# A change to a kernel

A Trainium2 kernel in raw Bass. Each change is traced through the code before it is run; then its result is given, and at the end why.

## The inputs

From the reference program:

~~~python
D_MODEL = 1024
BATCH = 1
SEQ = 512
DEPTH = 2
GRID_W = 64
CTX_LEN = 256
BRANCH = 256
MIX_WIDTH = 4 * BRANCH
CONV_K = 3
ATT_HEADS = 4
ATT_KV_HEADS = 2
HEAD_DIM = 64
ROPE_THETA = 10000.0
Q_BLOCK = 128
HG_HEADS = 4
HG_DK = BRANCH // HG_HEADS
HG_DV = BRANCH // HG_HEADS
HG_CHUNK = 64
FN_GROUPS = 4
FN_DIM = BRANCH // FN_GROUPS
EPS = 1e-6
IN_SPLITS = (256, 256, 256, 256,
             256, 128, 128, 256,
             256, 256, 256, 256, 256,
             256, 256)
IN_COLS = 3584
DEPTH_2 = 1
MEM_LEN = 256
ATTN_HEADS = 8
ATTN_KV_HEADS = 2
ATTN_HEAD_DIM = 64
ATTN_GROUP = ATTN_HEADS // ATTN_KV_HEADS
WINDOW = 128
ATTN_BLOCK = 128
DN_HEADS = 4
DN_HEAD_K = 128
DN_HEAD_V = 128
DN_CONV = 5
DN_CHUNK = 64
N_DIRS = 2
CROSS_HEADS = 4
CROSS_HEAD_DIM = D_MODEL // CROSS_HEADS
D_FF = -(-8 * D_MODEL // (3 * 256)) * 256
ATTN_WIDTH = ATTN_HEADS * ATTN_HEAD_DIM
DN_WIDTH = DN_HEADS * DN_HEAD_V
MIX_WIDTH_2 = ATTN_WIDTH + DN_WIDTH
_drawn_inputs = setup_inputs
def setup_inputs(seed=0):
    out = dict(first_inputs(seed))
    for name, value in second_inputs(seed + 1).items():
        if name != "x":
            out[name + "_2"] = value
    return out
def setup_inputs(seed=0):
    import zlib
    import numpy as np
    out = dict(_drawn_inputs(seed))
    spreads = {}
    factors = {'ctx': 6.41,
     'q_norm_g': 8.0,
     'k_norm_g': 8.0,
     'hgrn_lb': 4.22,
     'hgrn_norm_g': 2.711,
     'g_dn_out_2': 4.08,
     'attn_sink_2': 41.129,
     'g_mix_post_2': 3.407,
     'g_cross_pre_2': 4.478,
     'g_mem_2': 2.889,
     'g_cross_post_2': 12.92,
     'g_ffn_pre_2': 10.842,
     'g_ffn_post_2': 22.671}
    for name, (base, spread) in spreads.items():
        noise = np.random.default_rng([zlib.crc32(name.encode()), seed]).standard_normal(out[name].shape)
        drawn = base * np.exp(spread * noise) if base else spread * noise
        out[name] = __import__('jax').numpy.asarray(drawn.astype(out[name].dtype))
    for name, factor in factors.items():
        out[name] = (out[name] * factor).astype(out[name].dtype)
    return out
~~~

## The kernel

This version passes the check below. Parts that the changes do not touch are left out, as marked.

~~~python
from contextlib import ExitStack
import numpy as np
import concourse.bass as bass
from concourse import mybir
F32 = mybir.dt.float32
F32R = mybir.dt.float32r
I32 = mybir.dt.int32
ALU = mybir.AluOpType
ACT = mybir.ActivationFunctionType
AX = mybir.AxisListType
P = 128
D = 1024
# ... lines 13 to 15 left out
CH = 128
NCH, NLAT = TOK // CH, LAT // CH
EPS = 1e-6
DEPTH = 2
HD = 64
# ... lines 21 to 23 left out
SQ = 32
# ... lines 25 to 53 left out
def split_plan():
    stages = [("proj0", NPROJ, KT), ("out0", KT, KT), ("proj1", NPROJ, KT), ("out1", KT, KT), ("ab_2", 1, KT), ("proj_2", 22, KT),
              ("out_2", KT, KT), ("cq", KT, KT), ("co", KT, KT), ("gu", 44, KT), ("down", 3 * KT, 22)]
    chunks, chunk_at, tile_at, c, t = {}, {}, {}, 0, 0
# ... lines 58 to 61 left out
SPLIT_CHUNKS, SPLIT_AT, TILE_AT = split_plan()
# ... lines 63 to 92 left out
def build(nc, tokens, mem, positions, weights, const_d, const2_d, par_d, out):
    with ExitStack() as ctx:
        def sb(name, shape, dt=F32):
            return ctx.enter_context(nc.sbuf_tensor(name, shape, dt))
        def sem(name):
            return ctx.enter_context(nc.semaphore(name))
# ... lines 99 to 111 left out
        h, xn, proj, ring, const, work, scratch, state, qe_2, conv_tmp = bufs.values()
# ... lines 113 to 118 left out
        wide_ps = ctx.enter_context(nc.psum_tensor("wide_ps", [P, 2, 1024], F32))
# ... lines 120 to 138 left out
        HALF = [slice(0, HD), slice(HD, P)]
# ... lines 140 to 151 left out
        dve_chain, act_chain, pool_chain = sem("dve_chain"), sem("act_chain"), sem("pool_chain")
# ... lines 153 to 176 left out
        w_lead_ready, w_split = sem("w_lead_ready"), sem("w_split")
# ... lines 178 to 247 left out
        ROWS_BEHIND = {0: 4, 1: 5, 2: 6, 3: 7, 5: KT, 7: KT + 1}
        def lead_tile(k):
            return conv_tmp[:, :] if k == 2 else work[:, k, :]
# ... lines 251 to 257 stand in the diff
        flat = proj[:, :, :].rearrange("p n t -> p (n t)")
        spot = [0]
        def place(n):
# ... lines 261 to 270 left out
        more_2 = place(2 * LAT)
        o_dn = place(4 * LAT).rearrange("p (h t) -> p h t", h=4)
        def w_home(stage, n):
            if stage == "proj0" and n < 2:
                return flat[:, 8 * TOK + CHUNK * n:8 * TOK + CHUNK * (n + 1)]
            return ring[:, where(stage, n) % RING, :]
        def w_lead(m):
            if m == LAST_LEAD:
                return work_flat[:, 3 * TOK:3 * TOK + CHUNK]
            if m not in LEAD_SPOTS:
                return scratch[:, CHUNK * (m % 2):CHUNK * (m % 2 + 1)]
            if LEAD_SPOTS[m][0] == "out_2":
                return xn[:, CHUNK * LEAD_SPOTS[m][1]:CHUNK * (LEAD_SPOTS[m][1] + 1)]
            spot_at = {"proj0": 4 * TOK, "proj1": 4 * TOK, "ab_2": 22 * LAT + N_CONST2 + 2 * KT * CTX + 4 * LAT, "cq": 22 * LAT + N_CONST2 + 2 * KT * CTX,
                       "gu": 22 * LAT + N_CONST2 + 2 * KT * CTX}[LEAD_SPOTS[m][0]] + CHUNK * LEAD_SPOTS[m][1]
            return flat[:, spot_at:spot_at + CHUNK]
        def w_used(stage, v):
            return v.rearrange("p (k n) -> p k n", k=KT)[:, :, 0:32] if stage == "ab_2" else v
        FOUR_BANKS = ("cq", "gu")
# ... lines 290 to 315 left out
        g_tok, g_end, beta, g_neg, g_exp, s_decay = (
# ... lines 317 to 323 left out
        dn_lower = lambda u: by_head(xn_flat[:, 512 * u:512 * u + 512])
# ... lines 325 to 327 left out
        dn_inv_t = lambda p: (tri_straight if p % 2 else tri_across)[:, 512 * p:512 * p + 512]
        SQUARE = [slice(SQ * g, SQ * g + SQ) for g in range(P // SQ)]
        tri_pack = o_flat[:, 0:1024].rearrange("p (m c) -> p m c", c=SQ)
# ... lines 331 to 351 left out
        def dn_bank(n):
            ps = (wide_ps[:, 0, :], wide_ps[:, 1, :], pair_ps[:, :], duo_ps[:, :])[n // 2]
            return ps[:, 512 * (n % 2):512 * (n % 2) + 512]
        key_bank = lambda n: dn_bank(2 + 2 * (n % 2))[:, 0:CTX]
        def by_head2(v, s):
            return v.rearrange("p (e h t) -> p e h t", e=2, h=4)[:, s % 2]
        DN_CHUNKS = [0, 3, 1, 2]
        MIDDLE = (1, 2)
        DN_GROWN = [sum(2 - (c in (0, NLAT - 1)) for c in DN_CHUNKS[0:n + 1]) for n in range(NLAT)]
        def dn_unit(d, s):
            return 4 * (s // 2) + 2 * d + s % 2
        def chunk_at(d, s):
            return s if d == 0 else NLAT - 1 - s
# ... lines 365 to 370 left out
        CROSS = [(hd, c) for hd in range(4) for c in range(NLAT)]
# ... lines 372 to 382 left out
            sem(n) for n in ("w_s", "w_max", "w_exp", "w_p", "w_pt_ps", "w_pt", "w_o_ps", "w_out"))
        gate_step = sem("gate_step")
        G_TURNED, G_SUM, G_LOGS, G_DECAY, G_CUM_PS, G_CUM, G_EXP, G_DONE = 1, 2, 5, 6, 7, 9, 10, 11
# ... lines 386 to 397 stand in the diff
        do_sq, do_ss, do_rt, do_out = (sem(n) for n in ("do_sq", "do_ss", "do_rt", "do_out"))
        c_s, c_max, c_exp, c_p, c_pt_ps, c_pt, c_o_ps, c_out = (
            sem(n) for n in ("c_s", "c_max", "c_exp", "c_p", "c_pt_ps", "c_pt", "c_o_ps", "c_out"))
# ... lines 401 to 403 left out
        def _(sp):
            sp.dma_start(par[:, :], par_d).then_inc(par_landed, 16)
            lead = 4 * RING
            for c in range(lead):
# ... lines 408 to 412 left out
                if c in (5, 6):
                    sp.dma_start(w_home("proj0", c - 5), weights[where("proj0", c - 5)]).then_inc(first_landed[c - 5], 16)
# ... lines 415 to 433 left out
        def _(pool):
            def link(ins):
                pool_count[0] += 1
                ins.then_inc(pool_chain, 1)
# ... lines 438 to 500 left out
            pool.wait_ge(w_split, SPLIT_AT["proj_2"] + 1)
            split_weights("proj_2", range(1, 22))
            for n, c in enumerate(DN_CHUNKS):
                q = tile_2[:, DQ2:DQ2 + 4, c * CH:(c + 1) * CH]
                pool.wait_ge(dn_kq_ps, n + 1)
                for d in range(2):
                    if c == chunk_at(d, 0):
                        continue
                    pool.wait_ge(dn_grown, DN_GROWN[n] - (1 - d if c in MIDDLE else 0))
# ... lines 510 to 522 stand in the diff
                    u, c = dn_unit(d, s), chunk_at(d, s)
                    lo, hi = HALF
                    factor = beta[hi, c, 4 * d:4 * d + 4].unsqueeze(2).broadcast_to([HD, 4, HD])
                    link(pool.memset(dn_lower(u)[HALF[1 - d], :, HALF[d]], 0.0))
                    pool.tensor_tensor(dn_lower(u)[hi, :, hi], by_head2(dn_inv_t(u // 2), s)[hi], factor, ALU.mult).then_inc(dn_r, 1)
# ... lines 528 to 532 left out
            split_weights("out_2", range(2))
            split_weights("out_2", range(2, KT))
            split_weights("cq")
# ... lines 536 to 543 left out
        def _(act):
            act_count = [0]
            def link(ins):
                act_count[0] += 1
                ins.then_inc(act_chain, 1)
# ... lines 549 to 557 left out
            def inverse_root(dst, src, scale, done):
                logs_and_exps()
                link(act.activation(dst, src, ACT.Ln, bias=eps[:, 0:1], scale=scale))
                act.activation(dst, dst, ACT.Exp, scale=-0.5).then_inc(done, 1)
# ... lines 562 to 579 left out
            def modulation_row(n):
# ... lines 581 to 584 left out
                act.activation(mod_row_sb(n), mod_row_ps(ly, b), ACT.Copy).then_inc(mod_row, 1)
            def evacuate(stage, tile, chunks, w, dst, func=ACT.Copy, rows=P, bank=None, at=0):
                g = EVAC[stage] + tile
                if stage == "proj0" and tile < 2:
# ... lines 589 to 593 left out
            def weight_leads(stage, n, count=1):
                for i in range(n, n + count):
                    c, m = where(stage, i), SPLIT_AT[stage] + i
                    if stage == "proj0" and i < 2:
                        act.wait_ge(first_landed[i], 16)
                    else:
                        act.wait_ge(landed[c % RING], 16 * (c // RING + 1))
                    last = m - 2
                    while last in LEAD_SPOTS:
                        last -= 2
                    if m not in LEAD_SPOTS and m != LAST_LEAD and last >= 0:
                        act.wait_ge(chunk_used, SPLIT_STREAM[last] + 1)
                    act.activation(as_r(w_used(stage, w_lead(m))), w_used(stage, w_home(stage, i)), ACT.Copy).then_inc(w_lead_ready, 1)
            def leads_after(stage, tile, following=None):
                n = SPLIT_CHUNKS[stage]
                step = 3 if stage == "down" else 1
                for i in range(step * tile + 2, step * tile + 2 + step):
                    if i < n:
                        weight_leads(stage, i)
                    elif following:
                        weight_leads(following, i - n)
            def modulate(ly):
                for k in range(KT):
                    act.wait_ge(mod_ready, (2 * (k + 1), 2 * KT + 2)[ly])
                    act.wait_ge(scaled, 8 * ly + k + 1)
                    for s, (a, b) in enumerate(pieces(TOK)):
                        act.activation(xn_t[:, k, a:b], xn_t[:, k, a:b], ACT.Identity, bias=mod[:, ly, k, s:s + 1],
                                       scale=mod_scale[:, ly, k, s:s + 1]).then_inc(xn_ready, 1)
                    if k % 2:
                        act.wait_ge(xn_ready, 16 * ly + 2 * k + 2)
                        act.activation(as_r(lead_tile(k)), xn_t[:, k, :], ACT.Copy).then_inc(mod_lead, 1)
                    if ly == 0 and k in ROWS_BEHIND:
                        modulation_row(ROWS_BEHIND[k])
            def lower_bounds():
                act.wait_ge(lb_ready, 1)
                act.activation(lb, lb_e, other(ACT.Sigmoid)).then_inc(lb_ready, 1)
                act.activation(lb_rest, lb_e, other(ACT.Sigmoid), scale=-1.0).then_inc(lb_ready, 1)
            def gates(ly, j, d):
                f, k, one = hg_f(d), hg_k(j, d), slice(2 * d + j, 2 * d + j + 1)
                ins = act.activation(f, k, other(ACT.Sigmoid))
                if ly == 0:
                    act.activation(k, k, ACT.Sigmoid, scale=-1.0).then_inc(hg_gate, 1)
# ... lines 636 to 639 left out
                act.activation(k, k, ACT.Copy, scale=lb_rest[:, one]).then_inc(hg_gate, 1)
            def keys_by_token(ly, j, d):
                u = 4 * ly + 2 * j + d
                act.wait_ge(hg_kt_ps, u + 1)
                act.activation(k_tok(d), update_ps(d)[:, 0:TOK].rearrange("p (c f) -> p c f", c=NCH), ACT.Copy).then_inc(hg_kt, 1)
# ... lines 645 to 668 left out
            def query_key_leads(ly):
                act.wait_ge(qk_ready, 6 * ly + 3)
                act.wait_ge(hg_out, 2 * ly + 1)
                for t, w in qk_tiles(ly):
                    act.activation(as_r(qk_home(t)[:, 0:w]), proj[:, t, 0:w], ACT.Copy).then_inc(qk_lead, 1)
            def values_by_token(ly, j):
# ... lines 675 to 677 left out
                act.activation(hg_v, duo_ps[:, 0:TOK].rearrange("p (c f) -> p c f", c=NCH), ACT.Copy).then_inc(vt_ready, 1)
# ... lines 679 to 717 left out
            def attention(ly):
                act.wait_ge(vt_ps, 3 * ly + 3)
                act.activation(v_tok, pair_ps[:, 0:TOK].rearrange("p (c f) -> p c f", c=NCH), ACT.Copy).then_inc(vt_ready, 1)
# ... lines 721 to 729 left out
            def turned_copy(p, q):
# ... lines 731 to 734 left out
                act.activation(pair_probs_t(p)[:, 512 * q:512 * q + 512], turn_bank(g), ACT.Copy).then_inc(at_pt, 1)
            def fourier_copy(ly, g):
                act.wait_ge(ft_a_ps, FT_GROUP0[ly] + g + 1)
                act.activation(ft_buf[:, 2 * g:2 * g + 2, :], ft_group_bank(g).rearrange("p (t f) -> p t f", t=2), ACT.Copy).then_inc(ft_a, 1)
            def fourier_sines(ly, s, j):
                h = ft_half(s)
                act.wait_ge(ft_y_ps, 4 * ly + 2 * s + j + 1)
                act.activation(ft_sines(s, j), ft_bank(s, j)[:, h + 1:2 * h], ACT.Copy).then_inc(ft_sine, 1)
            def output(ly):
                act.wait_ge(mod_ready, 2 * KT + 3)
                for n in range(KT):
# ... lines 746 to 762 left out
                    for s, (a, b) in enumerate(pieces(w)):
                        ins = act.activation(resid[:, n % 2, a:b], wide_ps[:, g % 2, a:b], ACT.Copy,
                                             scale=mod[:, ly, 2 * KT + n, s:s + 1])
                        if b == w:
                            ins.then_inc(evacuated, 1)
# ... lines 768 to 828 left out
            def norm_leads(n, tiles=range(KT)):
                for k in tiles:
                    act.wait_ge(scaled, 8 * n + k + 1)
                    act.activation(as_r(lead_tile(k)[:, 0:LAT]), y_2[:, k, :], ACT.Copy).then_inc(norm_lead, 1)
# ... lines 833 to 837 left out
            def memory_values(n):
                act.wait_ge(chunk_used, PLAN["cv"] + 2 * n + 2)
                act.activation(val_c[:, :, 2 * n * P:2 * (n + 1) * P],
                               wide_ps[:, (EVAC["cv"] + n) % 2, :].rearrange("p (t n) -> p t n", t=2)[:, :, 0:2 * P],
                               ACT.Copy).then_inc(evacuated, 1)
# ... lines 843 to 854 left out
            def first_gate_steps():
                act.wait_ge(gate_step, G_SUM)
                logs_and_exps()
                act.activation(beta, ab[:, :, 8:16], ACT.Exp, scale=-1.0).then_inc(gate_step, 1)
# ... lines 859 to 864 left out
            for t in range(22):
# ... lines 866 to 869 left out
                if t == CUM_TILE + 1:
                    act.wait_ge(gate_step, G_CUM)
                    logs_and_exps()
                    act.activation(g_exp, g_neg, ACT.Exp, scale=-1.0).then_inc(gate_step, 1)
# ... lines 874 to 892 left out
            act.activation(v_tok[:, 0:NLAT, :], duo_ps[:, 0:LAT].rearrange("p (c f) -> p c f", c=NLAT), ACT.Copy).then_inc(v2_ready, 1)
            def window_transposed(n):
# ... lines 895 to 898 left out
                act.activation(probs_t(n)[:, 0:2 * (b - a)].rearrange("p (r t) -> p r t", r=2), win_turned[:, :, 0:b - a],
                               ACT.Copy).then_inc(w_pt, 1)
            for n in range(len(WIN) + 2):
# ... lines 902 to 907 left out
                for r in range(2):
                    p = probs(n)[:, r * (b - a):(r + 1) * (b - a)]
# ... lines 910 to 920 stand in the diff
                    last = CH - 1 if d == 0 else 0
                    e, ps = dn_e(n, d), by_head(dn_bank(d))
                    act.wait_ge(dn_g_ps, 2 * n + d + 1)
                    if n >= 2:
                        act.wait_ge(dn_x, 2 * n + d - 3)
                    for hd in range(4):
                        ins = act.activation(e[:, hd, :], ps[:, hd, :], ACT.Abs, bias=g_neg[:, c, 4 * d + hd:4 * d + hd + 1])
                    ins.then_inc(act_chain, 1)
                    act_count[0] += 1
                    done = act_count[0]
                    if c != chunk_at(d, 0):
                        if d and n >= 2:
                            act.wait_ge(dn_qg, DN_GROWN[n - 2])
                        act.activation(q_grow(0, c) if d == 0 else dn_grow(n), ps, ACT.Exp).then_inc(dn_grown, 1)
                    act.activation(s_decay[:, c, 4 * d:4 * d + 4], ps[:, :, last], ACT.Exp).then_inc(dn_g_used, 1)
                    act.wait_ge(act_chain, done)
                    act.activation(e, e, ACT.Exp, scale=-1.0).then_inc(dn_e_ready, 1)
# ... lines 938 to 946 stand in the diff
                if n == 1:
                    act.wait_ge(dn_x, 2 * NLAT)
                    act.wait_ge(dn_qg, DN_GROWN[NLAT - 1])
# ... lines 950 to 956 stand in the diff
            act.wait_ge(chunk_used, PLAN["cv_late"] + 2)
            act.activation(val_c[:, :, 6 * P:8 * P], dn_bank(7).rearrange("p (t n) -> p t n", t=2), ACT.Copy).then_inc(evacuated, 1)
# ... lines 959 to 964 stand in the diff
                        act.wait_ge(dn_v_end, 2 * s + d + 1)
                    else:
                        act.wait_ge(dn_v_ps, 2 * s + d + 1)
                    if s:
                        act.wait_ge(dn_o_ps, 2 * s + d - 1)
# ... lines 970 to 975 stand in the diff
                    if n >= 2:
                        act.wait_ge(do_ss, n - 1)
                    act.activation(sq[:, n % 2, 0:LAT], o_dn[:, n, :], ACT.Square).then_inc(do_sq, 1)
                if n:
                    m = n - 1
                    act.wait_ge(do_ss, m + 1)
                    if m >= 2:
                        act.wait_ge(do_out, m - 1)
# ... lines 984 to 990 stand in the diff
            def gained_leads(n, gain, before, stage):
                weight_leads(stage, 2)
                for k in range(KT):
                    act.wait_ge(x_ready, before + k + 1)
                    act.activation(as_r(lead_tile(k)[:, 0:LAT]), x_2[:, k, :], ACT.Copy, scale=prm[gain][:, k:k + 1]).then_inc(norm_lead, 1)
                    square(n, k, x_2[:, k, :], LAT)
                mean_root(n, LAT)
            closed("out_2", N_MIX_POST, 1, "cq")
            gained_leads(N_CROSS_PRE, "g_cross_pre", 0, "cq")
            for t in range(1, KT):
                leads_after("cq", t, "co")
            for m in range(len(CROSS) + 2):
                if m >= 2:
# ... lines 1004 to 1006 left out
                    act.activation(probs_t(m - 2)[:, 0:CTX], twin(m - 2)[:, 0:CTX], ACT.Copy).then_inc(c_pt, 1)
                if m < len(CROSS):
# ... lines 1009 to 1012 left out
                    act.activation(probs(m)[:, 0:CTX], quad(m)[:, 0:CTX], ACT.Exp, bias=neg_max2[:, one],
                                   scale=256 ** -0.5, accum_out=row_sum2[:, one]).then_inc(c_exp, 1)
            closed("co", N_CROSS_POST, 1, "gu")
            gained_leads(N_FFN_PRE, "g_ffn_pre", KT, "gu")
            for t in range(44):
                if t:
                    leads_after("gu", t, "down")
                if t % 2 == 0:
                    act.wait_ge(evacuated, EVAC["gu"] + t + 1)
# ... lines 1022 to 1030 left out
            for i, (a, b) in enumerate(TOKEN_HALVES):
                act.wait_ge(last_half, i + 1)
                act.activation(y_2[:, KT - 1, a:b], wide_ps[:, g % 2, 512 * i:512 * i + b - a], ACT.Copy).then_inc(evacuated, 1)
# ... lines 1034 to 1040 left out
        def _(dve):
            dve_count = [0]
            def link(ins):
                dve_count[0] += 1
                ins.then_inc(dve_chain, 1)
# ... lines 1046 to 1086 left out
            def level(ly, j, l):
                w, b = width(ly, HQ[0]), 1 << l
                cols = 32 * len(chunk_list(ly))
                for d in range(2):
# ... lines 1091 to 1106 left out
                    for r in range(2):
                        mine_of = halves(pair_scores[:, r, 0:2 * cols], b)[:, :, mine, :].rearrange("p (c n) b -> p c n b", c=len(chunk_list(ly)))
                        ins = dve.copy_predicated(mine_of, mask, score_bank(d, r)[:, 0:cols].rearrange("p (c n b) -> p c n b", b=b, n=HD // (2 * b)))
                    ins.then_inc(sc_ready, 1)
# ... lines 1111 to 1117 left out
            def states(ly, j, d):
# ... lines 1119 to 1123 left out
                ins = dve.tensor_copy(st[:, seq[1], :], new(seq[0]))
                for n in range(2, 2 * NCH):
                    link(ins)
                    was = seq[n - 1]
                    ins = dve.scalar_tensor_tensor(out=st[:, seq[n], :], in0=st[:, was, :], scalar=f[:, was, 0:1], in1=new(was),
                                                   op0=ALU.mult, op1=ALU.add)
                ins.then_inc(hg_s, 1)
# ... lines 1131 to 1362 left out
            for q in range(12):
# ... lines 1364 to 1368 left out
                for t in (0, 1, 3, 4):
                    off = t - 2
                    a, b = max(0, -off), LAT - max(0, off)
                    ins = dve.scalar_tensor_tensor(out=y[:, a:b], in0=x[:, a + off:b + off], scalar=taps[:, q, t:t + 1],
# ... lines 1373 to 1375 left out
                    else:
                        ins.then_inc(cv_sum, 1)
# ... lines 1378 to 1411 left out
            def lower_and_products(n, c):
                for d in range(2):
                    u = dn_unit(d, chunk_at(d, c))
                    last = CH - 1 if d == 0 else 0
                    kk, kq, e = by_head(dn_bank(2 + n % 2)), by_head(dn_bank(4 + n % 2)), dn_e(n, d)
                    dve.wait_ge(dn_kq_ps, n + 1)
                    dve.wait_ge(dn_e_ready, 2 * n + d + 1)
                    for hd in range(4):
                        dve.scalar_tensor_tensor(out=dn_lower(u)[:, hd, :], in0=kk[:, hd, :], scalar=beta[:, c, 4 * d + hd:4 * d + hd + 1],
                                                 in1=e[:, hd, :], op0=ALU.mult, op1=ALU.mult)
                    dve.tensor_copy(g_end[:, c, 4 * d:4 * d + 4], e[:, :, last])
                    dve.tensor_tensor(dn_qk(u), kq, e, ALU.mult).then_inc(dn_x, 1)
            def squares_turned(n):
                u = dn_unit(1, chunk_at(1, DN_CHUNKS[n]))
                dve.wait_ge(dn_x, 2 * n + 2)
# ... lines 1427 to 1433 stand in the diff
                link(dve.memset(o_flat[:, 1024:2048:SQ + 1], 1.0))
                for j in range(1, SQ - 1):
# ... lines 1436 to 1439 left out
                                           tri_solve[:, 0:j, j:j + 1].broadcast_to([P, j, left]), ALU.mult))
                    link(dve.tensor_tensor(rows, rows, tmp, ALU.add))
# ... lines 1442 to 1448 stand in the diff
            def half_masked(p):
                d = p % 2
# ... lines 1451 to 1457 left out
                dve.tensor_tensor(to_8(dn_half(p)), to_8(dn_bank(p % 2)), mask, ALU.mult).then_inc(dn_y, 1)
            def inverse_update(p):
# ... lines 1460 to 1462 left out
                dve.tensor_tensor(mine(dn_inv_t(p)), mine(dn_inv_t(p)), mine(dn_bank(2 + p % 2)), ALU.subtract)
                dve.tensor_tensor(other_side(dn_inv(p)), other_side(dn_inv(p)), other_side(dn_bank(4 + p % 2)),
                                  ALU.subtract).then_inc(dn_t, 1)
            def near_corners(n):
                for s in (2 * n, 2 * n + 1):
                    for d in range(2):
                        u, lo = dn_unit(d, s), HALF[0]
                        factor = beta[:, chunk_at(d, s), 4 * d:4 * d + 4].unsqueeze(2).broadcast_to([P, 4, HD])
                        dve.tensor_tensor(dn_lower(u)[lo, :, lo], by_head2(dn_inv_t(u // 2), s)[lo], factor[lo], ALU.mult)
            def corners(n):
                dve.wait_ge(dn_c_ps, n + 1)
                for s in (2 * n, 2 * n + 1):
                    for d in range(2):
                        u, c = dn_unit(d, s), chunk_at(d, s)
                        to = HALF[d]
                        factor = beta[:, c, 4 * d:4 * d + 4].unsqueeze(2).broadcast_to([P, 4, HD])
# ... lines 1479 to 1487 stand in the diff
                    half_masked(p)
# ... lines 1489 to 1498 stand in the diff
                    for d in range(2):
                        c = chunk_at(d, s)
                        dve.wait_ge(dn_ks_ps, 2 * s + d - 1)
                        for hd in range(4):
                            ins = dve.scalar_tensor_tensor(out=dn_rhs(d)[:, hd, :], in0=by_head(dn_bank(d))[:, hd, :],
                                                           scalar=g_exp[:, c, 4 * d + hd:4 * d + hd + 1],
                                                           in1=v_tok_2(c)[:, hd, :], op0=ALU.mult, op1=ALU.add)
                        ins.then_inc(dn_rhs_ready, 1)
                if s < NLAT - 1:
                    for d in range(2):
                        c = chunk_at(d, s)
# ... lines 1510 to 1515 stand in the diff
                        if s == 0:
                            dve.tensor_copy(s_dn[:, d], by_head(dn_bank(4 + d))).then_inc(dn_s, 1)
                        else:
                            for hd in range(4):
                                ins = dve.scalar_tensor_tensor(out=s_dn[:, d, hd, :], in0=s_dn[:, d, hd, :],
                                                               scalar=s_decay[:, c, 4 * d + hd:4 * d + hd + 1],
                                                               in1=by_head(dn_bank(4 + d))[:, hd, :], op0=ALU.mult, op1=ALU.add)
                            ins.then_inc(dn_s, 1)
                for d in range(2):
                    c = chunk_at(d, s)
                    o = o_dn[:, :, c * CH:(c + 1) * CH]
                    dve.wait_ge(dn_o_ps, 2 * s + d + 1)
                    if s < NLAT // 2:
                        dve.tensor_copy(o, by_head(dn_bank(6 + d))).then_inc(dn_o, 1)
                    else:
                        if d == 0 and s == NLAT // 2:
                            dve.wait_ge(dn_o, 2 * s)
                        dve.tensor_tensor(o, o, by_head(dn_bank(6 + d)), ALU.add).then_inc(dn_o, 1)
# ... lines 1534 to 1573 left out
            for m in range(len(CROSS) + 4):
# ... lines 1575 to 1585 left out
                if m >= 4:
                    n = m - 4
                    hd, c = CROSS[n]
# ... lines 1589 to 1594 left out
            for t in range(22):
                evacuate_scaled("gu", 2 * t, tile_2[:, t, :])
# ... lines 1597 to 1600 left out
                dve.wait_ge(evacuated, EVAC["gu"] + 2 * t + 2)
# ... lines 1602 to 1615 left out
        def _(pe):
# ... lines 1617 to 1744 left out
            def modulation_turn(n):
# ... lines 1746 to 1748 left out
                    pe.wait_ge(mod_ready, 2 * (n - 2) + 1)
                for t in range(2):
                    to, at = (first_mod_ps(b), 2 * (b + KT * t)) if n < KT else (mod_ps[ly], 2 * (2 * b + t))
# ... lines 1752 to 1757 stand in the diff
                    pe.matmul(ps[:, 0:RUN_COLS], zero[:, :], const[:, 0:RUN_COLS], start=True, stop=True)
            def norm_step(n, k, w):
                pe.wait_ge(sq_ready, 8 * n + k + 1)
# ... lines 1761 to 1870 left out
            def recurrent_piece(ly, slot):
# ... lines 1872 to 1874 left out
                if ly and slot == 3:
                    pe.wait_ge(evacuated, EVAC["proj1"] + LATE)
# ... lines 1877 to 1966 left out
            def fourier(ly):
                chunk = PLAN[f"dft{ly}"]
                first = FT_GROUP0[ly]
                for g, (s, j, t0) in enumerate(ft_groups(ly)):
                    lo = (0, LAT)[s]
# ... lines 1972 to 2067 left out
            def mix2_ready(k):
                if k < 4:
                    pe.wait_ge(mix_split, 14 + k + 1)
                else:
                    pe.wait_ge(x_split, X_SPLITS["out_2"] + k - 3)
# ... lines 2073 to 2108 left out
            project_two(("ab_2", 0), ("proj_2", 0), lead_tile, normed_2, LAT, after(X_SPLITS["ab_2"]))
            for t in range(22):
                if t == GATE_TILE:
                    pe.wait_ge(evacuated, EVAC["ab_2"] + 1)
# ... lines 2113 to 2194 left out
            for n, c in enumerate(DN_CHUNKS):
                run = slice(c * CH, (c + 1) * CH)
                wide = lambda v: v.broadcast_to([P, P])
                for d in range(2):
                    if n:
                        pe.wait_ge(dn_g_used, 2 * n + d - 1)
                    four(by_head(dn_bank(d)), lambda hd: wide(g_tok[:, c, 4 * d + hd:4 * d + hd + 1]), lambda hd: cst2[f"tri{d}"]).then_inc(dn_g_ps, 1)
                if n >= 2:
                    pe.wait_ge(dn_x, 2 * n - 2)
                four(by_head(dn_bank(2 + n % 2)), lambda hd: tile_2[:, DK2 + hd, run], lambda hd: tile_2[:, DK2 + hd, run])
                four(by_head(dn_bank(4 + n % 2)), lambda hd: tile_2[:, DK2 + hd, run], lambda hd: tile_2[:, DQ2 + hd, run]).then_inc(dn_kq_ps, 1)
# ... lines 2206 to 2212 left out
            def half_products(p):
                pe.wait_ge(tri_turned, TRI_READY[p // 2])
                pe.wait_ge(tri_placed, TRI_SET[p // 2])
# ... lines 2216 to 2222 left out
            def inverse_products(p):
                side = 1 - p % 2
                pe.wait_ge(dn_y, p + 1)
                if p == 0:
                    pe.wait_ge(dn_x, 2 * NLAT)
                    pe.wait_ge(dn_tok, NLAT)
                if p >= 2:
                    pe.wait_ge(dn_t, p - 1)
                for m in range(8):
                    at = slice(HD * m, HD * m + HD)
                    for rows in HALF:
                        pe.matmul(halves(dn_bank(2 + p % 2)[rows, at], SQ)[:, :, side, :], dn_inv(p)[rows, at],
                                  halves(dn_half(p)[rows, at], SQ)[:, :, side, :], start=True, stop=True, skip_group_check=True)
                    for rows in HALF:
                        last = pe.matmul(halves(dn_bank(4 + p % 2)[rows, at], SQ)[:, :, 1 - side, :], dn_half(p)[rows, at],
# ... lines 2238 to 2248 stand in the diff
                if p:
                    inverse_products(p - 1)
            pe.wait_ge(evacuated, EVAC["cv_late"] + 1)
            for n in range(2):
                pe.wait_ge(dn_t, 2 * n + 2)
                for m in range(8):
                    for d in range(2):
                        frm, to, p = HALF[1 - d], HALF[d], 2 * n + d
                        last = pe.matmul(dn_bank(6 + n)[to, HD * m:HD * m + HD], dn_lower(2 * p + m // 4)[frm, m % 4, to],
                                         dn_inv_t(p)[frm, HD * m:HD * m + HD], start=True, stop=True, skip_group_check=True)
                last.then_inc(dn_p_ps, 1)
            for n in range(2):
                pe.wait_ge(dn_p, n + 1)
# ... lines 2262 to 2267 left out
            for s in range(NLAT):
                at = [chunk_at(d, s) for d in range(2)]
                run = [slice(c * CH, (c + 1) * CH) for c in at]
                if s:
                    for d in range(2):
                        pe.wait_ge(dn_s, 2 * s + d - 1)
                        four(by_head(dn_bank(d)), lambda hd: tile_2[:, DK2 + hd, run[d]], lambda hd: s_dn[:, d, hd, :]).then_inc(dn_ks_ps, 1)
                    pe.wait_ge(dn_qg, DN_GROWN[NLAT - 1])
                    for d in range(2):
                        pe.wait_ge(dn_o, 2 * s + d - 1)
                        for hd in range(4):
                            pe.matmul(by_head(dn_bank(6 + d))[:, hd, :], s_dn[:, d, hd, :], q_grow(d, at[d])[:, hd, :], start=hd == 0, stop=False,
                                      skip_group_check=True)
                for d in range(2):
# ... lines 2282 to 2287 stand in the diff
                    four(by_head(dn_bank(2 + d)), lambda hd: dn_lower(u)[:, hd, :], lambda hd: rhs[:, hd, :]).then_inc(dn_v_ps, 1)
                if s < NLAT - 1:
                    for d in range(2):
# ... lines 2291 to 2297 stand in the diff
                    for hd in range(4):
                        last = pe.matmul(by_head(dn_bank(6 + d))[:, hd, :], dn_vn(d)[:, hd, :], dn_qk(u)[:, hd, :], start=s == 0, stop=True,
                                         skip_group_check=True)
                    last.then_inc(dn_o_ps, 1)
            def out_part(tiles, ks):
                for t in tiles:
                    pe.wait_ge(evacuated, EVAC["out_2"] + t - 1)
                    pe.wait_ge(w_split, SPLIT_AT["out_2"] + t + 1)
                for k in ks:
                    mix2_ready(k)
                    cols = slice(k * P, (k + 1) * P)
                    for t in tiles:
                        w_first, w_rest = as_r(w_lead(SPLIT_AT["out_2"] + t)), as_r(ring[:, where("out_2", t) % RING, :])
                        for p, (wt, x) in enumerate(((w_first, mix2_lead(k)), (w_first, tile_2[:, MIX2[k], :]), (w_rest, mix2_lead(k)))):
                            last = pe.matmul(proj_bank("out_2", t)[:, 0:LAT], wt[:, cols], as_r(x), start=k == 0 and p == 0,
# ... lines 2313 to 2325 left out
                project_split("out_2", n, range(KT), mix2_lead, lambda k: tile_2[:, MIX2[k], :], LAT)
# ... lines 2327 to 2329 left out
                    project_two(("cq", 0), ("cq", 1), lead_tile, normed_2, LAT, after(X_SPLITS["cq"]), N_CROSS_PRE)
                elif n == 2:
                    project_ahead("cq", n, lead_tile, normed_2, LAT)
                elif n > 2:
                    project_split("cq", n, range(KT), lead_tile, normed_2, LAT)
            pe.wait_ge(evacuated, EVAC["cq"] + KT)
            for m in range(len(CROSS) + 3):
                if m < len(CROSS):
                    hd, c = CROSS[m]
# ... lines 2339 to 2352 left out
                if m >= 3:
                    n = m - 3
                    hd, c = CROSS[n]
# ... lines 2356 to 2370 left out
                    project_two(("gu", 0), ("gu", 1), lead_tile, normed_2, LAT, after(X_SPLITS["gu"]), N_FFN_PRE)
                elif n == 2:
                    project_ahead("gu", n, lead_tile, normed_2, LAT)
                elif n > 2:
                    project_split("gu", n, range(KT), lead_tile, normed_2, LAT)
# ... lines 2376 to 2451 left out
def lay_out(i):
# ... lines 2453 to 2477 left out
    gu = a["w_gate_up_2"][0].reshape(D, 2, 22, P).transpose(0, 2, 1, 3).reshape(D, 44 * P)
# ... lines 2479 to 2516 left out
~~~

## The check

Each version is built for the chip and then run in the instruction-level simulator with its race detector on. The run must end, and the outputs must be finite and agree with the reference within bounds. A version can fail by a data race, a semaphore race, a deadlock, NaN or inf, wrong values, a read of memory that it has not written, or a refusal by the build. The simulator fills memory that was never written with NaN and refuses most reads of bytes that still belong to an earlier tile.

## Change 1, to the kernel above

~~~diff
--- before.py
+++ after.py
@@ -251,7 +251,8 @@
         def mix_lead(k):
             return (xn_t[:, 5, :], xn_t[:, 6, :], state_flat, xn_t[:, 0, :], xn_t[:, 7, :], work[:, 5, :],
                     conv_tmp[:, :], qe_2[:, :])[k]
-        LEAD_SPOTS = {SPLIT_AT[name] + n: (name, n) for name in ("proj0", "proj1", "ab_2", "out_2", "cq", "gu") for n in range(2)}
+        LEAD_SPOTS = {SPLIT_AT[name] + n: (name, n) for name in ("proj0", "proj1", "ab_2", "out_2", "cq", "gu")
+                       for n in range(3 if name == "out_2" else 2)}
         X_SPLITS = {"proj0": 0, "out0": KT, "proj1": KT + 1, "out1": 2 * KT + 1, "ab_2": 2 * KT + 2,
                     "out_2": 3 * KT + 2, "cq": 3 * KT + 6, "gu": 4 * KT + 6, "down": 5 * KT + 6}
         MIX_ORDER = [0, 1, 4, 5, 6, 7, 2, 3]
@@ -386,12 +387,15 @@
         GATE_TILE, CUM_TILE, ROPE_TILE = 2, 5, 2
         dn_g_ps, dn_g_used, dn_e_ready, dn_kq_ps, dn_x, dn_tok_ps, dn_tok = (
             sem(n) for n in ("dn_g_ps", "dn_g_used", "dn_e_ready", "dn_kq_ps", "dn_x", "dn_tok_ps", "dn_tok"))
-        dn_grown, dn_qg, dn_qk_ready = sem("dn_grown"), sem("dn_qg"), sem("dn_qk_ready")
+        dn_grown, dn_qg = sem("dn_grown"), sem("dn_qg")
+        tri_copied = dn_qk_ready = sem("dn_by_pool")
         dn_y_ps, dn_y, dn_z_ps, dn_t = (sem(n) for n in ("dn_y_ps", "dn_y", "dn_z_ps", "dn_t"))
         tri_placed, tri_turned = sem("tri_placed"), sem("tri_turned")
         TRI_COPIED, TRI_TURNED = NLAT * len(SQUARE), NLAT * len(SQUARE)
+        QK_READY = TRI_COPIED + 2 * NLAT
+        CORNERS_OUT = 2
         TRI_READY = [TRI_TURNED + 2 + len(SQUARE) * (n + 1) for n in range(2)]
-        TRI_SET = [TRI_COPIED + 2 + len(SQUARE) * (n + 1) for n in range(2)]
+        TRI_SET = [2 + len(SQUARE) * (n + 1) for n in range(2)]
         dn_p_ps, dn_p, dn_c_ps, dn_c, dn_r = (sem(n) for n in ("dn_p_ps", "dn_p", "dn_c_ps", "dn_c", "dn_r"))
         dn_ks_ps, dn_rhs_ready, dn_v_ps, dn_v, dn_v_end, dn_s_ps, dn_s, dn_o_ps, dn_o = (
             sem(n) for n in ("dn_ks_ps", "dn_rhs_ready", "dn_v_ps", "dn_v", "dn_v_end", "dn_s_ps", "dn_s", "dn_o_ps", "dn_o"))
@@ -510,13 +514,18 @@
                     grow = q_grow(0, c) if d == 0 else dn_grow(n)
                     ins = pool.tensor_tensor(q_grow(d, c), grow, q, ALU.mult).then_inc(dn_qg, 1)
                 pool.wait_ge(dn_qg, DN_GROWN[n])
+                u = dn_unit(0, c)
+                pool.wait_ge(dn_x, 2 * n + 1)
+                for run in SQUARE:
+                    pool.tensor_copy(tri_pack[run, 4 * u:4 * u + 4, :], dn_lower(u)[run, :, run]).then_inc(tri_copied, 1)
+                pool.wait_ge(tri_copied, len(SQUARE) * (n + 1))
             pool.wait_ge(dn_x, 2 * NLAT)
             pool.wait_ge(tri_turned, TRI_READY[1])
             for n, c in enumerate(DN_CHUNKS):
                 for d in range(2):
                     qk = dn_qk(dn_unit(d, chunk_at(d, c)))
                     pool.tensor_tensor(qk, qk, cst2[f"tri{d}"].unsqueeze(1).broadcast_to([P, 4, CH]), ALU.mult).then_inc(dn_qk_ready, 1)
-            pool.wait_ge(dn_qk_ready, 2 * NLAT)
+            pool.wait_ge(dn_qk_ready, QK_READY)
             for s in range(NLAT):
                 pool.wait_ge(dn_p_ps, s // 2 + 1)
                 for d in range(2):
@@ -910,11 +919,6 @@
                     one = slice(2 * (n % 2) + r, 2 * (n % 2) + r + 1)
                     act.activation(p, p, ACT.Exp, bias=neg_max2[:, one], accum_out=row_sum2[:, one]).then_inc(w_exp, 1)
                 act.activation(win_stat(sink_e, n), win_stat(sink_e, n), ACT.Exp).then_inc(w_exp, 1)
-            def squares_copied(n):
-                u = dn_unit(0, DN_CHUNKS[n])
-                act.wait_ge(dn_x, 2 * n + 1)
-                for run in SQUARE:
-                    act.activation(tri_pack[run, 4 * u:4 * u + 4, :], dn_lower(u)[run, :, run], ACT.Copy).then_inc(tri_placed, 1)
             logs_and_exps()
             for n, c in enumerate(DN_CHUNKS):
                 for d in range(2):
@@ -938,9 +942,6 @@
                 act.wait_ge(dn_tok_ps, n + 1)
                 act.activation(k_tok_2(c), by_head(dn_bank(6)), ACT.Copy)
                 act.activation(v_tok_2(c), by_head(dn_bank(7)), ACT.Copy).then_inc(dn_tok, 1)
-                if n:
-                    squares_copied(n - 1)
-            squares_copied(NLAT - 1)
             for n in range(KT):
                 act.wait_ge(chunk_used, PLAN["ck"] + n + 1)
                 act.activation(key_c[:, n, :], key_bank(n), ACT.Copy).then_inc(evacuated, 1)
@@ -950,7 +951,7 @@
                     for v in (tri_across, tri_straight):
                         act.activation(v, zero[:, 0:1].broadcast_to([P, 2048]), ACT.Copy).then_inc(tri_placed, 1)
             act.wait_ge(tri_turned, TRI_TURNED + 1)
-            act.wait_ge(tri_placed, TRI_COPIED + 2)
+            act.wait_ge(tri_placed, 2)
             for part in range(2):
                 for g in range(len(SQUARE)):
                     act.activation(square_place(tri_across, part, g), square_from(tri_back, part, g), ACT.Copy).then_inc(tri_placed, 1)
@@ -959,6 +960,15 @@
             for n in range(2):
                 act.wait_ge(dn_p_ps, n + 1)
                 act.activation(dn_corner(n), dn_bank(6 + n), ACT.Copy, scale=-1.0).then_inc(dn_p, 1)
+            act.wait_ge(dn_t, 4)
+            lo = HALF[0]
+            for s in (2, 3):
+                for d in range(2):
+                    u, c = dn_unit(d, s), chunk_at(d, s)
+                    for hd in range(4):
+                        ins = act.activation(dn_lower(u)[lo, hd, lo], by_head2(dn_inv_t(u // 2), s)[lo, hd, :], ACT.Copy,
+                                             scale=beta[lo, c, 4 * d + hd:4 * d + hd + 1])
+                    ins.then_inc(dn_p, 1)
             for s in range(NLAT):
                 for d in range(2):
                     if s < NLAT - 1:
@@ -970,6 +980,9 @@
                     act.activation(dn_vn(d), by_head(dn_bank(2 + d)), ACT.Copy).then_inc(dn_v, 1)
                 if s == 1:
                     weight_leads("out_2", 0, 2)
+                if s == 2:
+                    act.wait_ge(dn_v_ps, 6)
+                    weight_leads("out_2", 2)
             act.wait_ge(dn_o, 2 * NLAT)
             for n in range(5):
                 if n < 4:
@@ -984,7 +997,10 @@
                     inverse_root(work[:, 2 + m % 2, 0:LAT], pair_ps[:, 512 * (m % 2):512 * (m % 2) + LAT], 1.0 / P, do_rt)
             def closed(stage, n, chunks, following=None):
                 for t in range(KT):
-                    leads_after(stage, t, following)
+                    if stage != "out_2" or t >= 2:
+                        leads_after(stage, t, following)
+                    elif t == 0:
+                        weight_leads(stage, 3)
                     evacuate(stage, t, PLAN[stage] + chunks * (t + 1), LAT, y_2[:, t, :])
                     square(n, t, y_2[:, t, :], LAT)
                 mean_root(n, LAT)
@@ -1427,7 +1443,7 @@
                 for run in SQUARE:
                     dve.transpose(tri_pack[run, 4 * u:4 * u + 4, :], dn_lower(u)[run, :, run]).then_inc(tri_turned, 1)
             def squares_solved():
-                dve.wait_ge(tri_placed, TRI_COPIED)
+                dve.wait_ge(tri_copied, TRI_COPIED)
                 dve.wait_ge(tri_turned, TRI_TURNED)
                 link(dve.tensor_tensor(tri_pack, tri_pack, cst2["strict"].unsqueeze(1).broadcast_to([P, SQ, SQ]), ALU.mult))
                 link(dve.transpose(tri_solve, tri_pack.rearrange("p m c -> p c m")))
@@ -1442,7 +1458,7 @@
                 dve.transpose(tri_back.rearrange("p m t -> p t m"), tri_solve.rearrange("p c r -> p r c")).then_inc(tri_turned, 1)
                 dve.transpose(tri_pack.rearrange("p m t -> p t m"), tri_solve).then_inc(tri_turned, 1)
                 dve.wait_ge(tri_turned, TRI_TURNED + 2)
-                dve.wait_ge(tri_placed, TRI_COPIED + 2)
+                dve.wait_ge(tri_placed, 2)
                 for part in range(2):
                     for g in range(len(SQUARE)):
                         dve.tensor_copy(square_place(tri_straight, part, g), square_from(tri_pack, part, g)).then_inc(tri_turned, 1)
@@ -1479,9 +1495,7 @@
                         dve.tensor_tensor(dn_lower(u)[to, :, HALF[1 - d]], by_head2(dn_bank(n), s)[to], factor[to], ALU.mult).then_inc(dn_c, 1)
             for n, c in enumerate(DN_CHUNKS):
                 lower_and_products(n, c)
-                if n:
-                    squares_turned(n - 1)
-            squares_turned(NLAT - 1)
+                squares_turned(n)
             squares_solved()
             for p in range(5):
                 if p < 4:
@@ -1489,10 +1503,8 @@
                 if p:
                     inverse_update(p - 1)
             dve.wait_ge(dn_t, 4)
-            for n in range(2):
-                near_corners(n)
-            for n in range(2):
-                corners(n)
+            near_corners(0)
+            corners(0)
             for s in range(NLAT):
                 if s:
                     dve.wait_ge(dn_r, 4)
@@ -1510,6 +1522,8 @@
                         dve.wait_ge(dn_v_ps, 2 * s + d + 1)
                         dve.tensor_tensor(dn_vn_end(d), by_head(dn_bank(2 + d)), heads(g_end[:, c, 4 * d:4 * d + 4]),
                                           ALU.mult).then_inc(dn_v_end, 1)
+                    if s == 0:
+                        corners(1)
                     for d in range(2):
                         c = chunk_at(d, s)
                         dve.wait_ge(dn_s_ps, 2 * s + d + 1)
@@ -1752,6 +1766,7 @@
                     last = pe.matmul(to[:, at:at + 2], mod_row_sb(n)[:, t * P:(t + 1) * P], cst["pick"], start=True,
                                      stop=True, skip_group_check=True)
                 last.then_inc(mod_turned, 1)
+            RUN_BEHIND_VALUES = 6
             RUN_BEHIND = {N_LAYER1: 6, N_MIX_POST: 5, N_CROSS_POST: 5}
             def keep_running(ps, count):
                 for _ in range(count):
@@ -2238,11 +2253,12 @@
                                          halves(dn_inv(p)[rows, at], SQ)[:, :, 1 - side, :], start=True, stop=True,
                                          skip_group_check=True)
                 last.then_inc(dn_z_ps, 1)
-            pe.wait_ge(dn_g_used, 2 * NLAT)
             pe.wait_ge(dn_x, 2 * (NLAT - 1))
             for n in range(KT):
                 memory_keys(n)
             memory_values_late()
+            pe.wait_ge(dn_g_used, 2 * NLAT)
+            keep_running(dn_bank(0), RUN_BEHIND_VALUES)
             for p in range(5):
                 if p < 4:
                     half_products(p)
@@ -2282,6 +2298,8 @@
                     u = dn_unit(d, s)
                     pe.wait_ge(dn_r, 2 * s + d + 1)
                     pe.wait_ge(dn_c, 2 * s + d + 1)
+                    if s >= 2:
+                        pe.wait_ge(dn_p, CORNERS_OUT + 2 * s + d - 3)
                     if s:
                         pe.wait_ge(dn_rhs_ready, 2 * s + d - 1)
                     rhs = dn_rhs(d) if s else v_tok_2(at[d])
@@ -2291,7 +2309,7 @@
                         pe.wait_ge(dn_v_end, 2 * s + d + 1)
                         four(by_head(dn_bank(4 + d)), lambda hd: k_tok_2(at[d])[:, hd, :], lambda hd: dn_vn_end(d)[:, hd, :]).then_inc(dn_s_ps, 1)
                 if s == 0:
-                    pe.wait_ge(dn_qk_ready, 8)
+                    pe.wait_ge(dn_qk_ready, QK_READY)
                 for d in range(2):
                     u = dn_unit(d, s)
                     pe.wait_ge(dn_v, 2 * s + d + 1)
~~~

### Trace

1. The hunks in order.
   - `LEAD_SPOTS`: `out_2` gets a third spot, n = 2, so `w_lead` returns `xn[:, 2*CHUNK:3*CHUNK]`.
   - Semaphores: `tri_copied` and `dn_qk_ready` share `dn_by_pool`; `QK_READY`, `CORNERS_OUT` and `TRI_SET` are set.
   - Pool: takes over the forward square copies into `tri_pack`.
   - ACT: loses `squares_copied`; `tri_placed` wait becomes 2; scales near corners for s = 2, 3 with `dn_p` increments; `out_2` lead 2 moves to s == 2; `closed` issues lead 3 at t == 0.
   - DVE: `squares_turned(n)` directly; `corners(1)` moves into s == 0; `near_corners(1)` goes.
   - PE: `dn_g_used` wait moves behind the memory keys; six dummy matmuls into `dn_bank(0)`; new `dn_p` wait; `QK_READY` wait.

2. Pool copies. NLAT = 4 and `SQUARE` has 4 entries, so `TRI_COPIED` = 16 and `QK_READY` = 16 + 8 = 24. Is the shared semaphore ambiguous? Only Pool increments it. The waits go 4, 8, 12, 16 per trip, and the eight `dn_qk_ready` increments follow `tri_turned` ≥ `TRI_READY[1]`, which DVE reaches only after its own wait for 16. Each threshold is met by one set of increments. The read `dn_lower(u)[run, :, run]` waits on `dn_x` ≥ 2n+1, raised by a later DVE instruction than the d = 0 writes. Pool touches SBUF only. Closed.

3. `tri_placed`. Two zero fills are followed by copies of 4 per part: `TRI_SET` = [6, 10]. With the 16 copies gone, the waits for 2 mean exactly the fills. DVE's in-place use of `tri_pack` in `squares_solved` now waits on `tri_copied` ≥ 16 and `tri_turned` ≥ 16, so both halves of the pack are in. Closed.

4. ACT near corners. For s = 2, u = 4 and 6; for s = 3, u = 5 and 7; `dn_inv_t(u // 2)` names p = 2 and 3. `dn_t` ≥ 4 covers both subtractions for all p. The operands are [64, 64] on partitions 0-63 with a [64, 1] scale, legal on ScalarE, which takes a per-partition scale. Does PE still read these bytes? The `dn_p_ps` matmuls take `[frm, m % 4, to]`, the off-diagonal quarter, so they are disjoint. The increments take `dn_p` from 2 to 6; PE waits for 2 + 2s + d - 3: 3, 4 at s = 2 and 5, 6 at s = 3. Counts agree.

5. `corners(1)` in s == 0. It waits `dn_c_ps` ≥ 2, which PE raises before its s loop, so there is no cycle. It reads `dn_bank(1)`. PE next writes that bank at s = 1, d = 1 after `dn_s` ≥ 2; both `dn_s` increments follow `corners(1)` on DVE, whose queue the Trainium skill (PSUM page) calls strict FIFO. `dn_c` reaches 4 from `corners(0)` and 8 from `corners(1)`; PE waits 5 and above only at s = 2. The DVE `dn_v_end` work precedes it, so PE's `dn_s_ps` is not held. Closed.

6. PE run-up. The keys use banks 2 and 4, last read by DVE for n = 2, covered by `dn_x` ≥ 6. The dummy matmuls into bank 0 stand after `dn_g_used` ≥ 8, raised by ACT after its reads through that bank. The body of `memory_values_late` is left out; bank 7 is not judged from it.

7. The third lead spot. At s == 2 ACT runs `act.wait_ge(dn_v_ps, 6)` and `weight_leads("out_2", 2)`. Its destination is `xn[:, CHUNK * 2:CHUNK * 3]`. In `out_part`, `wt[:, cols]` with `cols = slice(k * P, (k + 1) * P)` for eight k needs 1024 columns, so the spot is columns 2048 to 3072. Who else lives there? `dn_lower(u)` is `xn_flat[:, 512 * u:512 * u + 512]`, so columns 2048 to 2560 are u = 4 and 2560 to 3072 are u = 5. (The definition of `xn_flat` is left out; its name, and the earlier spots 0 and 1 being filled right after s = 1, when u = 0..3 are dead, fit the same base.)

8. Which steps own u = 4 and 5? `dn_unit(d, s)` = 4*(s//2) + 2d + s%2. Step s = 2: d = 0 gives 4, d = 1 gives 6. Step s = 3: d = 0 gives 5, d = 1 gives 7. So the spot holds the forward matrices of steps 2 and 3, not both of step 2. After `dn_v_ps` ≥ 6, PE has finished u = 4 and 6; u = 5 is still to be read at s = 3 by `four(by_head(dn_bank(2 + d)), lambda hd: dn_lower(u)[:, hd, :], ...)`.

9. Does anything order that read before the ACT lead write? PE at s = 3, d = 0 waits on `dn_s` ≥ 5, `dn_o` ≥ 5, `dn_rhs_ready` ≥ 5, `dn_r` ≥ 7, `dn_c` ≥ 7 and `dn_p` ≥ 5. On ACT's side, `dn_v` = 6 is raised before the lead and `w_lead_ready` after it; PE does not wait on the latter there. ACT's waits before the lead are `dn_v_end`, `dn_o_ps`, `dn_v_ps` ≥ 6 and, in `weight_leads`, `landed`, a load semaphore. None follows the s = 3 matmul, which would need 7. With m in `LEAD_SPOTS`, the `chunk_used` guard is skipped too. The write and the read are therefore unordered. Pool's write of `dn_lower(5)[hi, :, hi]` (`dn_r` = 7) is unordered with it too, since `dn_v_ps` ≥ 6 implies only `dn_r` ≥ 6.

10. The remaining leads. `closed` issues 3 at t == 0, skips at t = 1, then t + 2 from t = 2, so every lead is issued once and in order. The `last` walk steps past spots to an earlier chunk. Counts hold.

11. Ranking. Shared semaphore, corner split and moved waits all close. The ACT write of the third `out_2` lead over `dn_lower(5)`, with PE's s = 3 read still ahead, is unordered in every schedule; wrong values would follow only where the race is let through. The forecast is a data race, dependent only on `xn_flat` starting where `xn` does.

Verdict before the run: it fails with a data race (chance of passing: 7 in 100).

### Result

The version failed with a data race.

~~~text
RaceCondition: Single-core race (core 0)
WRITE(xn_r) without proper synchronization with prior op WRITE(xn) which is Pool instruction #210, but this WRITE is only synchronized with Pool instructions through #209.
Prior Instruction I-604 :  PL Memset wait:S[dn_p_ps]>=2 out=[dt.float32@xn_set+395776:[[6144, 64], [128, 4], [1, 64]]] mode=Const constant=0  update:S[pool_chain]++1
Current Instruction I-2532 : ACT Activation wait:S[chunk_landed4]>=528 out=[dt.float32r@xn_r_set+2048:[[6144, 128], [1, 1024]]] in=[dt.float32@ring_set+4096:[[5120, 128], [1, 1024]], 0, 1, 0] func=ActivationFunctionType.Copy  update:S[w_lead_ready]++1
~~~

## Trying a fix

Steps 8 and 9 found it. ACT I-2532 writes 1024 columns from `xn_r_set+2048`. Pool I-604 starts at 395776 = 64 * 6144 + 2560, the `dn_lower(5)` memset before `dn_r` = 7. `dn_v_ps` at 6 covers Pool only through #209; the lead must follow `dn_v_ps` ≥ 7.

~~~diff
--- before.py
+++ after.py
@@ -981,6 +981,5 @@
                 if s == 1:
                     weight_leads("out_2", 0, 2)
-                if s == 2:
-                    act.wait_ge(dn_v_ps, 6)
+                if s == NLAT - 1:
                     weight_leads("out_2", 2)
             act.wait_ge(dn_o, 2 * NLAT)
~~~

At s = 3 ACT has already waited for `dn_v_ps` ≥ 8. PE raised 7 after waiting for `dn_r` ≥ 7, `dn_c` ≥ 7 and `dn_p` ≥ 5, so every printed writer and reader of `dn_lower(4)` and `dn_lower(5)` precedes the lead. No count or lead order changes, and both `dn_v` increments come first, so no cycle appears. The remaining risk is a left-out user of columns 2048 to 3072 of `xn` after the recurrence, or another fault that the race hid. Chance of passing: 85 in 100.

The patched version passed the check.

The pass confirms that the third lead no longer races; the patched version was not run on a chip. The patch cures the fault and keeps the spot. It gives up running that copy before ACT's step 3 work, and waits for `dn_v_ps` ≥ 8 where 7 suffices. "the lead must follow `dn_v_ps` ≥ 7" holds only while the lead stays in these columns. The other hunks passed together with this patch; no run tested them alone.

## Why change 1 failed

A write needs a chain of waits from every earlier access of its bytes by another engine; the rule comes from the code and the message. Before the change `w_lead` sent this lead to `scratch`, and `closed` issued it after `act.wait_ge(dn_o, 2 * NLAT)`, so neither place nor time touched the matrices. A chip could be harmed (not run): engines are ordered only by semaphores, as the Trainium skill's architecture page states, and PE's s = 3 product can read weights in place of the matrix.

The trace in hindsight. The forecast was right by the right cause. Steps 7 to 9 decided it, and they hold. Step 9 named PE's read and the Pool product of `dn_r` = 7; the message names the Memset queued directly before that product, in the same matrix. The result settles the base of `xn_flat`, which step 7 took from its name. Step 6 left bank 7 open because `memory_values_late` is not printed. The failing run does not settle it; the patched version leaves that order as it is and passed the check.

To carry over. When a buffer that is reused in pieces gains one more tenant, list which loop steps own each piece through the index function: here unit 5 belongs to step 3 though it lies beside unit 4 of step 2. Then check that the wait covers the last owner's writers and readers.
